# A change to a kernel

A Trainium2 kernel in raw Bass. Each change is traced through the code before it is run; then its result is given, and at the end why.

## The inputs

From the reference program:

~~~python
D_MODEL = 1024
BATCH = 1
SEQ = 1024
DEPTH = 2
GRID_W = 64
CTX_LEN = 256
N_MIXERS = 2
D_RNN = 1024
RG_HEADS = 8
RG_BLOCK = D_RNN // RG_HEADS
RG_CONV = 4
RG_C = 8.0
POOL_WINDOWS = (2, 4, 8, 16)
N_POOL_GROUPS = len(POOL_WINDOWS)
POOL_GROUP = D_MODEL // N_POOL_GROUPS
D_FF = 3 * D_MODEL
FFN_CONV = 3
N_MOD = 6
N_RG_LAYERS = (DEPTH + 1) // 2
N_POOL_LAYERS = DEPTH // 2
EPS = 1e-6
kernel_name = "hybrid_rglru_pool_dit_trunk"
_drawn_inputs = setup_inputs
def setup_inputs(seed: int = 0) -> dict:
    key = jax.random.key(seed)
    ks = iter(jax.random.split(key, 32))
    f32 = jnp.float32
    def nrm(shape, scale):
        return jax.random.normal(next(ks), shape, f32) * scale
    a0 = jax.random.uniform(next(ks), (N_RG_LAYERS, 2, D_RNN), f32, 0.9, 0.999)
    return {
        "x": nrm((BATCH, SEQ, D_MODEL), 1.0),
        "c": nrm((BATCH, D_MODEL), 1.0),
        "ctx": nrm((BATCH, CTX_LEN, D_MODEL), 1.0),
        "c_ctx": nrm((D_MODEL,), 1.0),
        "ada_w": nrm((DEPTH, D_MODEL, N_MOD * D_MODEL), 0.5 * D_MODEL ** -0.5),
        "ada_b": nrm((DEPTH, N_MOD * D_MODEL), 0.01),
        "norm_pre_mix": 1.0 + nrm((DEPTH, D_MODEL), 0.05),
        "norm_post_mix": 1.0 + nrm((DEPTH, D_MODEL), 0.05),
        "norm_pre_ffn": 1.0 + nrm((DEPTH, D_MODEL), 0.05),
        "norm_post_ffn": 1.0 + nrm((DEPTH, D_MODEL), 0.05),
        "rg_w_in": nrm((N_RG_LAYERS, D_MODEL, 2 * D_RNN), D_MODEL ** -0.5),
        "rg_conv_w": nrm((N_RG_LAYERS, RG_CONV, D_RNN), RG_CONV ** -0.5),
        "rg_conv_b": nrm((N_RG_LAYERS, D_RNN), 0.01),
        "rg_gate_a_w": nrm((N_RG_LAYERS, 2, RG_HEADS, RG_BLOCK, RG_BLOCK), RG_BLOCK ** -0.5),
        "rg_gate_a_b": nrm((N_RG_LAYERS, 2, D_RNN), 0.01),
        "rg_gate_x_w": nrm((N_RG_LAYERS, 2, RG_HEADS, RG_BLOCK, RG_BLOCK), RG_BLOCK ** -0.5),
        "rg_gate_x_b": nrm((N_RG_LAYERS, 2, D_RNN), 0.01),
        "rg_lambda": jnp.log(a0) - jnp.log1p(-a0),
        "rg_w_out": nrm((N_RG_LAYERS, D_RNN, D_MODEL), D_RNN ** -0.5),
        "pool_w": nrm((N_POOL_LAYERS, N_POOL_GROUPS, POOL_GROUP, POOL_GROUP), POOL_GROUP ** -0.5),
        "pool_b": nrm((N_POOL_LAYERS, D_MODEL), 0.01),
        "pool_scale": 1.0 + nrm((N_POOL_LAYERS, D_MODEL), 0.1),
        "ffn_w_up": nrm((DEPTH, D_MODEL, 2 * D_FF), D_MODEL ** -0.5),
        "ffn_conv_w": nrm((DEPTH, FFN_CONV, D_FF), FFN_CONV ** -0.5),
        "ffn_conv_b": nrm((DEPTH, D_FF), 0.01),
        "ffn_w_down": nrm((DEPTH, D_FF, D_MODEL), D_FF ** -0.5),
    }
def setup_inputs(seed=0):
    import zlib
    import numpy as np
    out = dict(_drawn_inputs(seed))
    spreads = {}
    factors = {'ctx': 4.244,
     'norm_post_mix': 2.679,
     'norm_post_ffn': 2.917,
     'rg_conv_b': 6.093,
     'rg_gate_a_b': 39.289,
     'rg_gate_x_b': 23.543,
     'pool_b': 8.0,
     'ffn_conv_b': 8.0}
    for name, (base, spread) in spreads.items():
        noise = np.random.default_rng([zlib.crc32(name.encode()), seed]).standard_normal(out[name].shape)
        drawn = base * np.exp(spread * noise) if base else spread * noise
        out[name] = __import__('jax').numpy.asarray(drawn.astype(out[name].dtype))
    for name, factor in factors.items():
        out[name] = (out[name] * factor).astype(out[name].dtype)
    return out
~~~

## The kernel

This version passes the check below. Parts that the changes do not touch are left out, as marked.

~~~python
from contextlib import ExitStack
import concourse.bass as bass
from concourse import mybir
P = 128
D = 1024
T = 1024
NC_ = 256
KT = D // P
HF = 512
NH = 8
FJ = 3 * D // P
GW = 64
# ... lines 13 to 38 left out
def build_trunk(nc, xT, ctxT, params, ada, wA, wB, wC, gatew, poolw, poolcnt, ident_in, outT):
    with ExitStack() as top:
# ... lines 41 to 44 left out
        def overlay(*plan):
            with ExitStack() as scope:
                out = []
                for n, item in enumerate(plan):
                    if isinstance(item, tuple):
                        out.append(sb(*item, scope=scope))
                    else:
                        sb(f"gap_{plan[-1][0]}_{n}", [P, int(item * 256)], scope=scope)
            return out
        WC_lo, F_lo, F_lo_last = overlay(
# ... lines 55 to 80 left out
        H_hi, H_lo = overlay(("H_hi", [P, KT, T], F32R), ("H_lo", [P, KT, T], F32R))
        ada_first, ctx_x, ctx_sq, diag_c = overlay(
            ("ada_first", [P, ADA0, D]), ("ctx_x", [P, KT, NC_]), ("ctx_sq", [P, KT, NC_]), ("diag_c", [P, 2, P]))
        rec, u, RA0, Hc_hi, Hc_lo, RA1, IB0, IB1, TH0, TH1, gw = overlay(
# ... lines 85 to 88 left out
        quad, red = overlay(128 + 1 / 128, ("quad", [P, 4, D]), ("red", [P, 4, P]))
        ada_part, = overlay(132, ("ada_part", [P, 2, KT, P]))
        X, = overlay(64, ("X", [P, KT, T]))
        T2_hi, T2_lo, T3_hi, T3_lo, T1_hi, T1_lo = overlay(
            64, *((f"T{n}_{part}", [P, KT // 2, HF], F32R) for n in (2, 3, 1) for part in ("hi", "lo")))
        T2_raw, = overlay(72, ("T2_raw", [P, KT // 2, HF]))
        T3_raw, = overlay(88, ("T3_raw", [P, KT // 2, HF]))
        T1_raw, = overlay(104, ("T1_raw", [P, KT // 2, HF]))
        Ub, V, F_hi, t1, U2, So_hi, So_lo, E = overlay(
            112, ("Ub", [P, T + 2]), ("V", [P, T]), ("F_hi", [P, T], F32R), ("t1", [P, HF]), ("U2", [P, HF]),
            ("So_hi", [P, 3 * HF], F32R), ("So_lo", [P, 3 * HF], F32R), ("E", [P, KT, P]))
        So_raw, = overlay(134 + 1 / 128, ("So_raw", [P, 3 * HF]))
        acc1, = overlay(124 + 1 / 128, ("acc1", [P, T]))
# ... lines 102 to 107 stand in the diff
        T_raw = ([T1_raw[:, k] for k in range(4)], [T2_raw[:, k] for k in range(4)],
                 [T3_raw[:, k] for k in range(4)], [V[:, 0:HF], V[:, HF:T], acc1[:, 0:HF], acc1[:, HF:T]])
        OPS = {"11": (W_hi["A"], W_lo["A"], 0), "12": (W_hi["A"], W_lo["A"], HF),
               "S3": (W_hi["B"], W_lo["B"], 0), "22": (W_hi["B"], W_lo["B"], HF),
               "S1": (So_hi, So_lo, 0), "S2": (So_hi, So_lo, HF), "S4": (So_hi, So_lo, 2 * HF)}
        AGAINST = {"11": (H_hi[:, 0:4, 0:HF], H_lo[:, 0:4, 0:HF]), "12": (H_hi[:, 4:8, 0:HF], H_lo[:, 4:8, 0:HF]),
                   "S4": (H_hi[:, 4:8, HF:T], H_lo[:, 4:8, HF:T]), "22": (T_hi[3], T_lo[3]),
# ... lines 115 to 133 left out
        ZT_hi, ZT_lo = overlay(("ZT_hi", [P, KT, T], F32R), ("ZT_lo", [P, KT, T], F32R))
        band, cnt1, edge = overlay(96, ("band", [P, BAND_AT[-1]], F32R), ("cnt1", [P, T]),
                                   ("edge", [P, len(WINDOWS), 2, GW]))
        pool_w, spare = overlay(128 + 1 / 128, ("pool_w", [P, 2, D]), ("spare", [P, 2 * D], F32R))
        cc, cnt_row = overlay(145 + 1 / 128, ("cc", [P, 3, len(WINDOWS) * KT]), ("cnt_row", [P, P]))
        cnt3, = overlay(120 + 1 / 128, ("cnt3", [P, T]))
        cnt = (raw["C"][:], cnt1[:], Ub[:, 0:T], cnt3[:])
        ps = top.enter_context(nc.psum_tensor("ps", [P, 8, 512], F32))
# ... lines 142 to 162 left out
        ada_out, ada_added, coef_ready = sem("ada_out"), sem("ada_added"), sem("coef_ready")
        sq_made, sum_even, sum_odd = ([sem(f"{n}{h}") for h in range(2)] for n in ("sq_made", "sum_even", "sum_odd"))
        sum_both, sum_last = ([sem(f"{n}{h}") for h in range(2)] for n in ("sum_both", "sum_last"))
        ssq_done, rms_made = ([sem(f"{n}{h}") for h in range(2)] for n in ("ssq_done", "rms_made"))
# ... lines 167 to 188 left out
        cdiag_step, pool_evac, pool_biased = sem("cnt_diag_made"), sem("pool_evac"), sem("pool_biased")
# ... lines 190 to 198 left out
        def hs(h):
            return slice(h * HF, h * HF + HF)
# ... lines 201 to 205 left out
            return H_BASE[1] + GATED.index((h, k)) + 1
        FILL = {0: 0, 1: 2, 3: 4}
        AFFINE_BASE = {0: 0, 1: 8, 3: 16}
        BOX_TILES = (6, 7, 4, 5, 2, 3, 0, 1) + tuple(range(KT))
        def cnt_diag(n):
# ... lines 211 to 221 stand in the diff
        def evens_to(q, h):
            return sum(chain_end(n, h) - 1 if form(n, h) == "chain" else 3 for n in range(q))
        def odds_to(q, h):
            return adds_to(q, h, 0, 2)
        def both_to(q, h):
            return adds_to(q, h, 0, 1)
        def trees_to(q, h):
            return sum(form(n, h) == "tree" for n in range(q))
# ... lines 230 to 235 stand in the diff
        def square_cols(q, h, p):
            src, at = square_slot(q, h, p)
            return src[:, at:at + HF]
        def ssq_bank(q, h):
            return 2 if q in (3, 7) else 6 + h if q == 4 else 4 + h
        def rb_bank(q, h):
            return 3 if q in (3, 7) and h == 0 else 6 + h
        def wait_h(eng, fill, h, k):
            eng.wait_ge(h_ready[k % 2], 8 * (fill // 2) + 4 * h + k // 2 + 1)
# ... lines 245 to 389 left out
        def _(pe):
            def product(s, w_cols, pieces, first=True, last=True):
                for w, part in ((W_hi[s], 0), (W_hi[s], 1), (W_lo[s], 0)):
                    for out, hi, lo in pieces:
                        mm = pe.matmul(out, w[:, w_cols:w_cols + P], (hi, lo)[part],
                                       start=first and w is W_hi[s] and part == 0,
                                       stop=last and w is W_lo[s])
                return mm
            def piece(banks, hi, lo, k, h):
                return banks[:, h], hi[:, k, hs(h)], lo[:, k, hs(h)]
# ... lines 400 to 404 left out
            def first_units(fill, units, h, context=None):
                for s, n, banks in units:
                    pe.wait_ge(w_ready[s], n + 1)
                    for k in range(KT):
                        wait_h(pe, fill, h, k)
                        pieces = [piece(banks, H_hi, H_lo, k, h)]
                        if context is not None and h == 1 and s == "A":
# ... lines 412 to 421 left out
            def column_sums(q, h, src, at, first, last):
                for t in range(4):
                    mm = pe.matmul(ps[:, ssq_bank(q, h), 4 * h + t:4 * h + t + 1], src[:, at + t * P:at + t * P + P],
                                   ones[:, 0:1], start=first and t == 0, stop=last and t == 3)
                if last:
                    mm.then_inc(ssq_done[h], 1)
            def square_sums(q, h):
                last, total = square_slot(q, h, KT - 1), square_slot(q, h, 0)
                kind = form(q, h)
                if kind == "chain":
                    end = chain_end(q, h)
                    if q == 2:
                        for p in range(end, KT):
                            pe.wait_ge(sq_made[h], 8 * q + p + 1)
                            column_sums(q, h, *square_slot(q, h, p), p == end, False)
                    pe.wait_ge(sum_even[h], evens_to(q + 1, h))
                    column_sums(q, h, *total, q != 2 or end == KT, q == 2 or end == KT)
# ... lines 439 to 457 stand in the diff
                    mm = pe.matmul(ps[:, rb_bank(q, h), t * P:t * P + P],
                                   rstd[:, 4 * h + t:4 * h + t + 1].to_broadcast([P, P]), ident[:],
                                   start=True, stop=True)
                mm.then_inc(rb_done[h], 1)
            def norm(q, h):
                square_sums(q, h)
                spread(q, h)
# ... lines 465 to 489 left out
            norm(0, 0)
            norm(0, 1)
            def head(hd, last=False):
# ... lines 493 to 499 left out
                for gi in range(4):
                    if gi == 0:
                        pe.wait_ge(rec_evac, hd + 1)
                    elif gi == 1:
# ... lines 504 to 507 left out
                    for out, src in ((ps[:, b, 0:NC_], u[:, 0:NC_]), (ps[:, b + 1], u[:, LAT:LAT + HF]),
                                     (ps[:, b + 2], u[:, LAT + HF:TA])):
# ... lines 510 to 551 left out
            for m in range(KT):
# ... lines 553 to 555 left out
                for k in range(KT):
# ... lines 557 to 561 left out
                    if (m, k) == (1, 3):
                        square_sums(1, 0)
                    if (m, k) == (1, 7):
                        spread(1, 0)
                    if (m, k) == (5, 5):
                        square_sums(2, 0)
                    if (m, k) == (6, 1):
                        spread(2, 0)
# ... lines 570 to 572 left out
            def down(L, j):
# ... lines 574 to 577 left out
                for m in range(KT):
# ... lines 579 to 583 left out
                    elif m < 2:
# ... lines 585 to 587 left out
                    elif m == 2:
# ... lines 589 to 594 left out
            def down_last(L):
# ... lines 596 to 598 left out
                def half_tile(n, last):
                    h, m = divmod(n, KT)
                    s, hi, lo = ("A", W_hi["B"], W_lo["B"]) if last else ("C", F_hi, F_lo_last)
                    return product(s, m * P, [(ps[:, bank[n % 6]], hi[:, hs(h)], lo[:, hs(h)])], not last, last)
# ... lines 603 to 614 left out
                for n in range(6, 2 * KT):
                    if n == KT:
                        pe.wait_ge(last_ready, 2 * L + 2)
                    pe.wait_ge(d_added, 8 * (c - 1) + n - 5)
                    half_tile(n, False)
# ... lines 620 to 628 stand in the diff
            def quarter(name, t, first=False):
                hi, lo, at = OPS[name]
                right = AGAINST[name]
                pe.wait_ge(op_ready, ready_at(name, t, first))
                for k in range(KT // 2):
                    if first and name == "22":
                        pe.wait_ge(t4_lo, 4 * (t // UP) + k + 1)
                    elif first and name in MADE_ORDER[:3]:
                        pe.wait_ge(t_lo, 12 * (t // UP) + 4 * MADE_ORDER.index(name) + k + 1)
                    for w, part in ((hi, 0), (hi, 1), (lo, 0)):
                        mm = pe.matmul(ps[:, OUT[name]], w[:, at + k * P:at + k * P + P], right[part][:, k],
                                       start=k == 0 and w is hi and part == 0,
                                       stop=k == KT // 2 - 1 and w is lo)
# ... lines 642 to 664 left out
            def first_pair(L, h):
# ... lines 666 to 669 left out
                for (s, banks), k in order:
# ... lines 671 to 673 left out
                    if (L, h, s) == (0, 0, "A"):
                        if k == 0:
                            pe.wait_ge(y_evac, KT + 5)
                        if k == 3:
                            square_sums(1, 1)
                        if k == 7:
                            spread(1, 1)
                    mm = product(s, k * P, [piece(banks, H_hi, H_lo, k, h)], k == 0, k == KT - 1)
                    if h == 1 and k == KT - 1:
# ... lines 683 to 689 stand in the diff
                if L == 0:
                    pe.wait_ge(u_evac, 1)
                    pe.wait_ge(cols_full, 16)
                    pe.matmul(ps[:, 0, 8:8 + 4 * KT], cnt_row[0:4 * KT], ident[0:4 * KT, 0:4 * KT],
                              start=True, stop=True).then_inc(cols_made, 1)
# ... lines 695 to 704 left out
            norm(4, 0)
            def z_tile(i):
                b = 2 * (i % 3)
                if i == 0:
                    pe.wait_ge(poolw_full, 16)
                if i >= 3:
                    pe.wait_ge(zt_lo, i - 2)
                for g in range(4):
                    if i % 4 == 0:
                        pe.wait_ge(tile_affine, 2 * i + 2 * g + 2)
                    for k in range(2):
                        c = (g % 2) * 512 + k * 256
                        mm = pe.matmul(ps[:, b + g // 2, (g % 2) * 256:(g % 2) * 256 + 256],
                                       Y[:, 2 * g + k, i * P:i * P + P], pool_w[:, g // 2, c:c + 256],
                                       start=k == 0, stop=k == 1)
                mm.then_inc(z_done, 1)
            def window_sums(n):
# ... lines 722 to 742 left out
                        continue
                    at = BAND_AT[g] + (r0 - first) * GW
                    for z in (ZT_hi, ZT_lo):
                        pe.matmul(out[:, (r0 - 8 * h) * GW:(r1 - 8 * h) * GW], z[:, i, mt * P:mt * P + P],
                                  band[:, at:at + (r1 - r0) * GW], start=False, stop=False)
# ... lines 748 to 768 stand in the diff
        def _(act):
            A = act.activation
            def round_hi(s, n):
                act.wait_ge(raw_full[s], 16 * n + 16)
                if not (isinstance(n, int) and n == 0):
# ... lines 774 to 781 left out
            def round_op(name, L, j):
# ... lines 783 to 794 left out
                        act.wait_ge(unit_done[s], N_STD + 2 * L + 2)
                    else:
                        act.wait_ge(op_done, done_at(name, t - 1))
                A(dst[:, at:at + HF], src[:, src_at:src_at + HF], ACT.Copy).then_inc(op_hi, 1)
            def square(q, h, p, src, scale=1.0, bias=0.0):
# ... lines 800 to 810 stand in the diff
                elif p >= 4:
                    act.wait_ge((sum_even, sum_odd)[p % 2][h], (evens_to, odds_to)[p % 2](q, h) + p // 2 - 1)
                A(square_cols(q, h, p), src, ACT.Square, scale=scale, bias=bias).then_inc(sq_made[h], 1)
            def norm_root(q, h):
                act.wait_ge(ssq_done[h], q + 1)
                A(rms[:, 4 * h:4 * h + 4], ps[:, ssq_bank(q, h), 4 * h:4 * h + 4], ACT.Sqrt, scale=1.0 / D,
                  bias=eps[:, 0:1]).then_inc(rms_made[h], 1)
# ... lines 818 to 844 left out
            norm_root(0, 0)
            round_hi("B", 0)
            norm_root(0, 1)
            act.wait_ge(caffine, KT)
            A(Hc_hi[:], ctx_x[:], ACT.Copy).then_inc(chi, 1)
            act.wait_ge(coef_ready, 1)
# ... lines 851 to 924 left out
                A(Y[:, m, hs(0)], ps[:, m], ACT.Copy).then_inc(y_evac, 1)
                if m == 1:
                    round_hi("B", NH + 4)
            def squares_x(q, i, h, ms):
# ... lines 929 to 944 stand in the diff
            for m in range(KT):
                s, n = "AB"[m % 2], NH + REPEATED + m // 2
                act.wait_ge(unit_done[s], n + 1)
                if m < KT - 1:
                    round_hi(s, n + 1)
                if m == 5:
                    fill_ffn(0, 0, (0, 1))
                if m == 6:
                    fill_ffn(0, 0, (4, 5))
# ... lines 954 to 956 left out
                if m == KT - 1:
                    fill_ffn(0, 0, (6, 7))
# ... lines 959 to 961 left out
                if m == 0:
                    norm_root(1, 0)
                if m in (1, 2, 3):
                    squares_x(2, 0, 0, ((0, 1), (2, 3, 4), (5, 6, 7))[m - 1])
                if m == 4:
                    norm_root(2, 0)
                if m == 5:
                    fill_ffn(0, 0, (2, 3))
            norm_root(1, 1)
            act.wait_ge(out0_done, KT)
            round_down(0, 0)
            squares_x(2, 0, 1, range(KT))
            norm_root(2, 1)
            fill_ffn(0, 1)
# ... lines 976 to 1060 left out
            def ffn(L):
                q = 3 + 4 * L
                ffn_first(L)
                ffn_step(L, 2)
                with act.Fori(3, FJ - 1) as j:
                    ffn_step(L, j)
                ffn_step(L, FJ - 1)
# ... lines 1068 to 1076 stand in the diff
                    act.wait_ge(x_scaled, 32 + 8 * h + k + 1)
                    A(Y[:, k, hs(h)], Y[:, k, hs(h)], ACT.Identity, bias=M[:, 48 + k:49 + k])\
                        .then_inc(tile_affine, 1)
# ... lines 1080 to 1094 stand in the diff
            for s in "AB":
                act.wait_ge(raw_full[s], 16 * (N_STD + FJ) + 16)
                A(W_hi[s][:], raw[s][:], ACT.Copy).then_inc(w_hi[s], 1)
            for n in range(2 * KT):
                h, mt = n // KT, BOX_TILES[n]
                act.wait_ge(pool_evac, n + 1)
# ... lines 1101 to 1110 stand in the diff
            TT = pool.tensor_tensor
            def lo_of_unit(s, n):
                pool.wait_ge(w_hi[s], n + 1)
                TT(W_lo[s][:], raw[s][:], W_hi[s][:].bitcast(F32), ALU.subtract).then_inc(w_ready[s], 1)
            def lo_of_odd(i, h, ks=range(1, KT, 2)):
# ... lines 1116 to 1119 left out
            def odd_sum(q, h, p):
                pool.wait_ge(sq_made[h], 8 * q + p + 1)
                if p > 3:
                    pool.wait_ge(sum_odd[h], odds_to(q, h) + p // 2 - 1)
                to = square_cols(q, h, 1)
                TT(to, to, square_cols(q, h, p), ALU.add).then_inc(sum_odd[h], 1)
            def odd_sums(q, h):
                for p in (3, 5):
                    odd_sum(q, h, p)
# ... lines 1129 to 1136 left out
            def add_odd(i, h, ms):
                for m in ms:
                    if i == 0 and h == 0:
                        pool.wait_ge(res_full[m // 2], 16)
                    if i % 2:
                        pool.wait_ge((x_full, res_full)[h][m // 2], 16 * (i // 2 + 2))
                    pool.wait_ge(y_scaled, 16 * i + 8 * h + m + 1)
                    TT(X[:, m, hs(h)], X[:, m, hs(h)], Y[:, m, hs(h)], ALU.add).then_inc(x_new[1], 1)
            def combine(name, L, j):
                t, n = step_at(L, j), N_STD + FJ * L + j
                A1, A2, B1, B2 = (raw[s][:, hs(h)] for s in "AB" for h in range(2))
                S1_, S2_, S4_ = (So_raw[:, i * HF:i * HF + HF] for i in range(3))
# ... lines 1149 to 1151 left out
                if before is None:
                    pool.wait_ge(raw_full["B"], 16 * n + 16)
                    pool.wait_ge(raw_full["A"], 16 * n + 16)
                else:
                    pool.wait_ge(made, made_at(before, t))
# ... lines 1157 to 1176 stand in the diff
                    pool.memset(Ub[:, 0:1], 0.0)
                    pool.memset(Ub[:, T + 1:T + 2], 0.0)
                lo_of_odd(1 + 2 * L, h)
            pool.memset(ones[:], 1.0).then_inc(memset_done, 1)
            pool.memset(eps[:], EPS).then_inc(memset_done, 1)
            pool.memset(s_exp[:], 0.0).then_inc(memset_done, 1)
            odd_sums(0, 0)
            odd_sums(0, 1)
# ... lines 1185 to 1229 left out
            add_odd(0, 0, (1, 3))
            lo_of_unit("A", NH + 6)
            add_odd(0, 0, (5, 7))
# ... lines 1233 to 1241 left out
            add_odd(0, 1, (1, 3, 5, 7))
            fill_ffn(0, 1)
            def lo_of_op(name, L, j):
                t = step_at(L, j)
                hi, lo, at = OPS[name]
                if name in ("S1", "S2", "S4"):
                    src = So_raw[:, at:at + HF]
                    if name != "S4":
                        pool.wait_ge(made, made_at("S2" if name == "S1" else "S4", t))
                else:
                    src = raw["A" if name[0] == "1" else "B"][:, at:at + HF]
                pool.wait_ge(op_hi, ready_at(name, t, isinstance(j, int) and j == 2))
                TT(lo[:, at:at + HF], src, hi[:, at:at + HF].bitcast(F32), ALU.subtract).then_inc(op_ready, 1)
# ... lines 1255 to 1297 left out
                for name in READY_ORDER[2:]:
                    lo_of_op(name, L, j + 1)
            def ffn(L):
                ffn_first(L)
                ffn_step(L, 2)
# ... lines 1303 to 1312 stand in the diff
                pool.wait_ge(band_step, 2 * g + 1)
                pool.affine_select(edge[:, g], edge[:, g], [[-GW, 2], [-1, GW]], ALU.is_ge, 0.0, base=w // 2,
                                   channel_multiplier=1).then_inc(band_step, 1)
                pool.wait_ge(band_step, 2 * g + 2)
                pool.affine_select(edge[:, g], edge[:, g], [[GW, 2], [1, GW]], ALU.is_ge, 0.0, base=w // 2 - 1,
                                   channel_multiplier=-1).then_inc(band_step, 1)
            pool.wait_ge(band_step, 9)
# ... lines 1320 to 1325 stand in the diff
                TT(rows[:, 1:w], edge[:, g, 0:1].to_broadcast([P, w - 1, GW]),
                   edge[:, g, 1:2].to_broadcast([P, w - 1, GW]), ALU.add).then_inc(band_ready, 1)
            pool.wait_ge(cols_ready, 1)
            def count_diagonal(n):
                h, g = n // 4, BOX_TILES[2 * n] // 2
# ... lines 1331 to 1335 left out
                   cc[:, 0, 8 * g + 4 * h:8 * g + 4 * h + 4].unsqueeze(2).to_broadcast([P, 4, P]), ALU.mult)\
                    .then_inc(cdiag_step, 1)
            for n in range(6):
                count_diagonal(n)
            for s in "AB":
# ... lines 1341 to 1352 stand in the diff
            def even_sum(q, h, p):
                dve.wait_ge(sq_made[h], 8 * q + p + 1)
                if p > 2:
                    dve.wait_ge(sum_even[h], evens_to(q, h) + p // 2 - 1)
                to = square_cols(q, h, 0)
                TT(to, to, square_cols(q, h, p), ALU.add).then_inc(sum_even[h], 1)
            def merge_sums(q, h):
                total, odd = square_cols(q, h, 0), square_cols(q, h, 1)
# ... lines 1361 to 1370 stand in the diff
                    if p > 1:
                        dve.wait_ge(sum_even[h], evens_to(q, h) + p - 1)
                    to = square_cols(q, h, 0)
                    TT(to, to, square_cols(q, h, p), ALU.add).then_inc(sum_even[h], 1)
            def even_sums(q, h):
# ... lines 1376 to 1381 stand in the diff
                if q:
                    dve.wait_ge(rb_done[h], q)
                dve.reciprocal(rstd[:, c], rms[:, c]).then_inc(rstd_made[h], 1)
            def ada_sum(p, i):
                dve.wait_ge(ada_out, NH + 1 + p)
# ... lines 1387 to 1391 left out
            def ada_quad(hd):
                dve.wait_ge(quad_full, 16 * hd + 16)
                dve.wait_ge(gate_evac, 4 * hd + 4)
                total = ps[:, 5, :].rearrange("p (u m) -> p u m", u=4)
                for k in range(KT):
                    rows, s_k = quad[:, :, k * P:k * P + P], silu_c[:, k, 0:1]
                    if k == 0:
                        TS(total, rows, s_k, None, ALU.mult).then_inc(quad_step, 1)
                        continue
                    dve.wait_ge(quad_step, 7 * hd + k)
                    if k < KT - 1:
                        STT(total, rows, s_k, total, ALU.mult, ALU.add).then_inc(quad_step, 1)
                    else:
                        dve.wait_ge(ada_out, hd + 1)
                        STT(red[:], rows, s_k, total, ALU.mult, ALU.add).then_inc(red_made, 4)
# ... lines 1407 to 1419 left out
            def scale_tiles(i, q, h, src, fill=True, ks=range(KT)):
                dve.wait_ge(rb_done[h], q + 1)
                for k in ks:
                    STT(Y[:, k, hs(h)], src[:, k, hs(h)], cA[:, i, k:k + 1], ps[:, rb_bank(q, h)],
                        ALU.mult, ALU.mult).then_inc(x_scaled, 1)
                    if fill and k % 2:
# ... lines 1426 to 1430 left out
            def gate_tiles(i, q, h, ms):
                dve.wait_ge(rb_done[h], q + 1)
                for m in ms:
                    STT(Y[:, m, hs(h)], Y[:, m, hs(h)], cG[:, i, m:m + 1], ps[:, rb_bank(q, h)],
                        ALU.mult, ALU.mult).then_inc(y_scaled, 1)
                    if m % 2:
                        if i == 0 and h == 0:
                            dve.wait_ge(res_full[m // 2], 16)
                        if i % 2:
                            dve.wait_ge((x_full, res_full)[h][m // 2], 16 * (i // 2 + 2))
# ... lines 1441 to 1471 stand in the diff
                scale_tiles(i + 1, q + 1, 1, X, fill)
            dve.wait_ge(softplus_step, 2)
            TS(sp[:, 2], sp[:, 1], 1.0, None, ALU.add).then_inc(softplus_step, 1)
            dve.wait_ge(softplus_step, 4)
            TS(sp[:, 4], sp[:, 2], -1.0, None, ALU.add).then_inc(softplus_step, 1)
# ... lines 1477 to 1526 left out
            STT(cAc[:], Mc[:, 8:16], 1.0, col("npre_mix", 0, 8), ALU.add, ALU.mult).then_inc(coef_ready, 1)
            norm_scale(0, 0)
            dve.wait_ge(coef_ready, 1)
# ... lines 1530 to 1533 left out
            norm_scale(0, 1)
# ... lines 1535 to 1547 left out
            def scans(hd, d, iu=iu_made):
# ... lines 1549 to 1552 left out
                dve.wait_ge(iu, n if iu is iu_made else 1)
# ... lines 1554 to 1571 left out
            def head(hd, last=False):
# ... lines 1573 to 1578 left out
                if last:
# ... lines 1580 to 1582 left out
                    gates(0, 0, 0).then_inc(coef_ready, 1)
# ... lines 1584 to 1599 left out
            chain_sums(1, 0, range(1, KT))
            add_ada_bias(ps[:, 7, 0:4], ADA0 + 4 * (NH - 1), 4, NH + 1)
            dve.wait_ge(ada_added, NH + 1)
            gates(1, 0, 1).then_inc(coef_ready, 1)
            norm_scale(1, 0)
            ada_sum(0, 1)
            dve.wait_ge(coef_ready, 2)
            gate_tiles(0, 1, 0, range(KT))
            chain_sums(2, 0, range(1, KT))
            chain_sums(1, 1, range(1, 4))
            norm_scale(2, 0)
            chain_sums(1, 1, (4,))
            scale_tiles(1, 2, 0, X, ks=range(6))
            chain_sums(1, 1, (5, 6))
            scale_tiles(1, 2, 0, X, ks=(6, 7))
            dve.wait_ge(sq_made[1], 16)
            dve.tensor_copy(Y[:, KT - 1, hs(1)], ps[:, 3]).then_inc(y_evac, 1)
            norm_scale(1, 1)
            ada_sum(0, 0)
            dve.wait_ge(y_evac, 2 * KT)
            gate_tiles(0, 1, 1, range(KT))
            chain_sums(2, 1, range(1, chain_end(2, 1)))
            norm_scale(2, 1)
# ... lines 1623 to 1631 left out
            def later_coefs():
# ... lines 1633 to 1638 left out
                gates(3, 1, 1).then_inc(coef_ready, 1)
                dve.wait_ge(coef_ready, 4)
# ... lines 1641 to 1644 left out
            def add_down_last(L):
                i, q = 1 + 2 * L, 3 + 4 * L
                for n in range(2 * KT):
                    h, m = divmod(n, KT)
                    dve.wait_ge(d_done, 8 * (FJ * (L + 1) - 2) + n + 1)
                    TT(Y[:, m, hs(h)], Y[:, m, hs(h)], ps[:, (6, 7, 0, 1, 4, 5)[n % 6]], ALU.add)\
                        .then_inc(d_added, 1)
                    if n == 3 and L == 0:
# ... lines 1653 to 1669 stand in the diff
                dve.wait_ge(affine_made, AFFINE_BASE[i] + 8)
                def minus(out, x, y):
                    return TT(out, x, y, ALU.subtract)
                for k in range(half):
                    minus(T_raw[0][k], Y[:, k, hs(1)], Y[:, k, hs(0)]).then_inc(t_raw, 1)
# ... lines 1675 to 1747 left out
            def ffn_step(L, j):
# ... lines 1749 to 1752 left out
                u_0, u_1 = Ub[:, 1:HF + 1], Ub[:, HF + 1:T + 1]
# ... lines 1754 to 1804 left out
            next_stream(3, 1, False, z_lo)
            for i in range(2, KT):
                z_lo(i)
            for n in range(2 * KT):
                h, mt = n // KT, BOX_TILES[n]
                if n < KT and n % 2 == 0:
                    dve.wait_ge(cnt_full[mt // 2], 16)
                dve.wait_ge(pool_mm, n + 1)
                TT(Y[:, mt, hs(h)], ps[:, n % 4], cnt[mt // 2][:, hs(h)], ALU.mult).then_inc(pool_evac, 1)
                if n in (4, 6, 8):
# ... lines 1815 to 1828 stand in the diff
def kernel(**inputs):
    import numpy as np
    import concourse.bacc as bacc
    from concourse.bass_utils import run_bass_kernel_spmd as run
# ... lines 1833 to 1863 left out
    aps = [nc.dram_tensor(k, v.shape, F32, kind="ExternalInput").ap() for k, v in arrays.items()]
    out = nc.dram_tensor("outT", (P, KT, T), F32, kind="ExternalOutput").ap()
# ... lines 1866 to 1868 left out
~~~

## The check

Each version is built for the chip and then run in the instruction-level simulator with its race detector on. The run must end, and the outputs must be finite and agree with the reference within bounds. A version can fail by a data race, a semaphore race, a deadlock, NaN or inf, wrong values, a read of memory that it has not written, or a refusal by the build. The simulator fills memory that was never written with NaN and refuses most reads of bytes that still belong to an earlier tile.

## Change 1, to the kernel above

~~~diff
--- before.py
+++ after.py
@@ -102,6 +102,8 @@
         E_first, = overlay(128 + 1 / 128, ("E_first", [P, KT, P]))
         sq2, = overlay(96, ("sq2", [P, KT, HF]))
         sq1, = overlay(112, ("sq1", [P, KT, HF]))
+        sq4, = overlay(96, ("sq4", [P, 4, HF]))
+        sq6, = overlay(128 + 1 / 128, ("sq6", [P, 4, HF]))
         acc = (V, acc1)
         T_hi = (T1_hi[:], T2_hi[:], T3_hi[:], H_hi[:, 0:KT // 2, HF:T])
         T_lo = (T1_lo[:], T2_lo[:], T3_lo[:], H_lo[:, 0:KT // 2, HF:T])
@@ -211,11 +213,9 @@
             b = n % 6
             return (W_hi["C"][:], spare[:, 0:D], spare[:, D:2 * D])[b // 2][:, b % 2 * HF:b % 2 * HF + HF]
         def form(q, h):
-            if q in (1, 2):
-                return "chain"
-            return "tree" if q == 0 or q % 2 and h == 0 else "late" if q % 2 else "early"
+            return "chain" if q == 1 or q and q % 2 == 0 else "tree"
         def adds_to(q, h, chain, pairs, tree=0):
-            each = {"chain": chain, "tree": pairs + tree, "late": pairs, "early": pairs}
+            each = {"chain": chain, "tree": pairs + tree}
             return sum(each[form(n, h)] for n in range(q))
         def chain_end(q, h):
             return KT - q if q in (1, 2) and h == 1 else KT
@@ -230,6 +230,8 @@
         def square_slot(q, h, p):
             if q in (1, 2):
                 return (sq1, sq2)[q - 1][:, p], 0
+            if q in (4, 6) and h == 0:
+                return (sq4, sq6)[q // 2 - 2][:, (p - 1) % 3 + 1 if p else 0], 0
             if q % 2 == 0 and q:
                 return (acc + tuple(S))[p % 4], p // 4 * HF
             return acc[p] if p < 2 else S[p % 2], h * HF
@@ -439,19 +441,9 @@
                     if q == 1 and end < KT:
                         pe.wait_ge(sq_made[h], 8 * q + KT)
                         column_sums(q, h, *last, False, True)
-                elif kind == "tree":
+                else:
                     pe.wait_ge(sum_last[h], trees_to(q + 1, h))
                     column_sums(q, h, *total, True, True)
-                elif kind == "late":
-                    pe.wait_ge(sum_both[h], both_to(q + 1, h))
-                    column_sums(q, h, *total, True, False)
-                    pe.wait_ge(sq_made[h], 8 * q + 8)
-                    column_sums(q, h, *last, False, True)
-                else:
-                    pe.wait_ge(sq_made[h], 8 * q + 8)
-                    column_sums(q, h, *last, True, False)
-                    pe.wait_ge(sum_both[h], both_to(q + 1, h))
-                    column_sums(q, h, *total, False, True)
             def spread(q, h):
                 pe.wait_ge(rstd_made[h], q + 1)
                 for t in range(4):
@@ -620,9 +612,9 @@
                     half_tile(n, True).then_inc(d_done, 1)
                     if n == 7 and L == 0:
                         ada_columns(4 * NH + 2 * FJ, 2, ps[:, 3, 0:2])
-                    if n == 10:
+                    if n == 9:
                         square_sums(q, 0)
-                    if n == 12:
+                    if n == 11:
                         spread(q, 0)
                 square_sums(q, 1)
                 spread(q, 1)
@@ -683,7 +675,7 @@
                         mm.then_inc(unit_done[s], 1)
             def ffn(L):
                 for h in range(2):
-                    if L or h:
+                    if h:
                         norm(2 + 4 * L, h)
                     first_pair(L, h)
                 unit("A", N_STD + 2 * L + 1, AB23)
@@ -748,21 +740,20 @@
                 for i in own:
                     mm = less_count(ZT_lo, i, start=False, stop=i == own[-1])
                 mm.then_inc(pool_mm, 1)
-            for i in range(2):
+            for i in range(4):
                 z_tile(i)
-            square_sums(4, 1)
-            z_tile(2)
-            spread(4, 1)
-            z_tile(3)
+            norm(4, 1)
             for i in range(4, KT):
                 z_tile(i)
             for n in range(2 * KT):
                 window_sums(n)
+                if n == 9:
+                    square_sums(5, 0)
                 if n == 10:
-                    square_sums(5, 0)
-                if n == 12:
                     spread(5, 0)
+            square_sums(6, 0)
             square_sums(5, 1)
+            spread(6, 0)
             spread(5, 1)
             ffn(1)
         @block.scalar
@@ -800,11 +791,11 @@
                 if q in (1, 2):
                     if h == 1 and p == 0:
                         act.wait_ge(ssq_done[0], q + 1)
-                elif q % 2 == 0 and q:
-                    if h == 1:
-                        act.wait_ge(ssq_done[0], q + 1)
-                    else:
-                        act.wait_ge(ssq_done[p // 4], q)
+                elif q in (4, 6):
+                    if h == 1 and p == 0:
+                        act.wait_ge(ssq_done[1], q)
+                    if h == 0 and p > 3:
+                        act.wait_ge(sum_even[0], evens_to(q, 0) + p - 3)
                 elif p < 2:
                     if q:
                         act.wait_ge(ssq_done[1], q)
@@ -929,16 +920,6 @@
                 for m in ms:
                     wait_new(act, i, h, m)
                     square(q, h, m, X[:, m, hs(h)])
-            def next_stream(q, i, fill):
-                squares_x(q + 1, i, 0, range(KT))
-                norm_root(q + 1, 0)
-                squares_x(q + 1, i, 1, range(4))
-                if fill is not None:
-                    fill(0)
-                squares_x(q + 1, i, 1, range(4, KT))
-                norm_root(q + 1, 1)
-                if fill is not None:
-                    fill(1)
             def fill_ffn(L, h, ks=range(KT)):
                 act.wait_ge(coef_ready, 2 + 2 * L)
                 fill_h(1 + 2 * L, L, 1, h, ks)
@@ -1068,9 +1049,12 @@
                 for n in range(2 * KT):
                     act.wait_ge(d_added, 8 * (FJ * (L + 1) - 2) + n + 1)
                     square(q, n // KT, n % KT, Y[:, n % KT, hs(n // KT)])
-                    if n == 11:
+                    if n == 9:
                         norm_root(q, 0)
-                norm_root(q, 1)
+                    if n in (13, 14) and L == 0:
+                        squares_x(4, 1, 0, (2 * n - 26, 2 * n - 25))
+                if L:
+                    norm_root(q, 1)
             ffn(0)
             def affine(h):
                 for k in range(KT):
@@ -1080,15 +1064,19 @@
             def z_hi(i):
                 act.wait_ge(z_done, i + 1)
                 A(ZT_hi[:, i], flat((AB01, AB23, AB45)[i % 3]), ACT.Copy).then_inc(zt_hi, 1)
-            def pool_start(h):
-                if h == 0:
-                    act.wait_ge(coef_ready, 4)
-                    affine(0)
-                else:
-                    for i in range(3):
-                        z_hi(i)
-                    affine(1)
-            next_stream(3, 1, pool_start)
+            squares_x(4, 1, 0, range(4, KT))
+            norm_root(3, 1)
+            norm_root(4, 0)
+            act.wait_ge(coef_ready, 4)
+            squares_x(4, 1, 1, (0, 1))
+            affine(0)
+            squares_x(4, 1, 1, (2, 3))
+            z_hi(0)
+            squares_x(4, 1, 1, range(4, KT))
+            norm_root(4, 1)
+            z_hi(1)
+            z_hi(2)
+            affine(1)
             for i in range(3, KT):
                 z_hi(i)
             act.wait_ge(d_done, 8 * FJ)
@@ -1101,10 +1089,18 @@
                 square(5, h, n % KT, Y[:, mt, hs(h)], col("pool_scale", mt), pbs[:, mt:mt + 1])
                 A(Y[:, mt, hs(h)], Y[:, mt, hs(h)], ACT.Identity, scale=col("pool_scale", mt),
                   bias=pbs[:, mt:mt + 1]).then_inc(pool_biased, 1)
-                if n == 11:
+                if n == 9:
                     norm_root(5, 0)
+                if n in (12, 13):
+                    squares_x(6, 2, 0, (2 * n - 24, 2 * n - 23))
+                if n == 14:
+                    squares_x(6, 2, 0, range(4, KT))
+            norm_root(6, 0)
             norm_root(5, 1)
-            next_stream(5, 2, lambda h: fill_ffn(1, h))
+            fill_ffn(1, 0)
+            squares_x(6, 2, 1, range(KT))
+            norm_root(6, 1)
+            fill_ffn(1, 1)
             ffn(1)
         @block.gpsimd
         def _(pool):
@@ -1157,20 +1153,6 @@
                 if name != "S3" and not (isinstance(t, int) and t == 1):
                     pool.wait_ge(op_done, done_at(name, t - 1))
                 TT(dst, a, b, op).then_inc(made, 1)
-            def next_stream(q, i, lo):
-                add_odd(i, 0, (1, 3, 5))
-                odd_sum(q + 1, 0, 3)
-                add_odd(i, 0, (7,))
-                odd_sum(q + 1, 0, 5)
-                add_odd(i, 1, (1, 3))
-                if lo:
-                    lo(0)
-                add_odd(i, 1, (5,))
-                odd_sum(q + 1, 1, 3)
-                add_odd(i, 1, (7,))
-                odd_sum(q + 1, 1, 5)
-                if lo:
-                    lo(1)
             def fill_ffn(L, h):
                 if h == 1 - L:
                     pool.wait_ge(ssq_done[1], 2)
@@ -1303,10 +1285,14 @@
                 with pool.Fori(3, FJ - 1) as j:
                     ffn_step(L, j)
                 ffn_step(L, FJ - 1)
-                for h in range(2):
-                    odd_sums(3 + 4 * L, h)
+                q, i = 3 + 4 * L, 1 + 2 * L
+                odd_sums(q, 0)
+                odd_sum(q, 1, 3)
+                add_odd(i, 0, (1, 3))
+                odd_sum(q, 1, 5)
+                add_odd(i, 0, (5, 7))
+                add_odd(i, 1, (1, 3, 5, 7))
             ffn(0)
-            next_stream(3, 1, None)
             pool.wait_ge(ada_out, NH + 1 + FJ)
             pool.memset(edge[:], 1.0).then_inc(band_step, 1)
             for g, w in enumerate(WINDOWS):
@@ -1320,6 +1306,7 @@
             pool.memset(edge[GW:P, :, 0], 0.0)
             pool.memset(edge[0:GW, :, 1], 0.0).then_inc(band_step, 1)
             pool.wait_ge(band_step, 10)
+            pool.wait_ge(ssq_done[0], 5)
             for g, w in enumerate(WINDOWS):
                 rows = band[:, BAND_AT[g]:BAND_AT[g + 1]].rearrange("p (r c) -> p r c", c=GW)
                 TT(rows[:, 0:w + 1:w], edge[:, g], edge[:, g], ALU.mult).then_inc(band_ready, 1)
@@ -1341,12 +1328,15 @@
                 lo_of_unit(s, N_STD + 2)
             for n in (6, 7):
                 count_diagonal(n)
-            for h in range(2):
-                odd_sums(5, h)
-            next_stream(5, 2, lambda h: fill_ffn(1, h))
+            odd_sums(5, 0)
+            add_odd(2, 0, (1,))
+            odd_sum(5, 1, 3)
+            add_odd(2, 0, (3, 5, 7))
+            odd_sum(5, 1, 5)
+            fill_ffn(1, 0)
+            add_odd(2, 1, (1, 3, 5, 7))
+            fill_ffn(1, 1)
             ffn(1)
-            add_odd(3, 0, (1, 3, 5, 7))
-            add_odd(3, 1, (1, 3, 5, 7))
         @block.vector
         def _(dve):
             TT, STT, TS = dve.tensor_tensor, dve.scalar_tensor_tensor, dve.tensor_scalar
@@ -1361,10 +1351,11 @@
                 dve.wait_ge(sum_even[h], evens_to(q, h) + 3)
                 dve.wait_ge(sum_odd[h], odds_to(q, h) + 2)
                 TT(total, total, odd, ALU.add).then_inc(sum_both[h], 1)
-                if form(q, h) == "tree":
-                    dve.wait_ge(sum_both[h], both_to(q, h) + 1)
-                    dve.wait_ge(sq_made[h], 8 * q + 8)
-                    TT(total, total, square_cols(q, h, KT - 1), ALU.add).then_inc(sum_last[h], 1)
+            def last_sum(q, h):
+                total = square_cols(q, h, 0)
+                dve.wait_ge(sum_both[h], both_to(q, h) + 1)
+                dve.wait_ge(sq_made[h], 8 * q + 8)
+                TT(total, total, square_cols(q, h, KT - 1), ALU.add).then_inc(sum_last[h], 1)
             def chain_sums(q, h, ps_):
                 for p in ps_:
                     dve.wait_ge(sq_made[h], 8 * q + p + 1)
@@ -1376,6 +1367,7 @@
                 for p in range(2, KT, 2):
                     even_sum(q, h, p)
                 merge_sums(q, h)
+                last_sum(q, h)
             def norm_scale(q, h):
                 c = slice(4 * h, 4 * h + 4)
                 dve.wait_ge(rms_made[h], q + 1)
@@ -1441,31 +1433,12 @@
                         dve.wait_ge(y_scaled, 16 * i + 8 * h + m)
                         TT(X[:, m - 1, hs(h)], X[:, m - 1, hs(h)], Y[:, m - 1, hs(h)], ALU.add)\
                             .then_inc(x_new[0], 1)
-            def last_gates(q, i):
-                even_sum(q, 1, 6)
-                merge_sums(q, 1)
-                gate_tiles(i, q, 0, (4, 5))
-                norm_scale(q, 1)
-                gate_tiles(i, q, 0, (6, 7))
             def next_stream(q, i, fill, late=None):
-                even_sum(q + 1, 0, 2)
-                even_sum(q + 1, 0, 4)
-                if q == 5:
-                    dve.wait_ge(pool_biased, 2 * KT)
-                gate_tiles(i, q, 1, (0, 1))
-                even_sum(q + 1, 0, 6)
-                merge_sums(q + 1, 0)
-                gate_tiles(i, q, 1, (2, 3))
-                norm_scale(q + 1, 0)
                 scale_tiles(i + 1, q + 1, 0, X, fill)
-                gate_tiles(i, q, 1, (4, 5))
-                even_sum(q + 1, 1, 2)
-                gate_tiles(i, q, 1, (6, 7))
-                even_sum(q + 1, 1, 4)
-                even_sum(q + 1, 1, 6)
-                merge_sums(q + 1, 1)
+                gate_tiles(i, q, 1, range(4 if late else 0, KT))
                 if late:
                     late(0)
+                chain_sums(q + 1, 1, range(1, KT))
                 norm_scale(q + 1, 1)
                 if late:
                     late(1)
@@ -1653,17 +1626,31 @@
                         ada_sum(FJ - 1, 1)
                     if n == 9 and L == 0:
                         later_coefs()
-                    if n in (4, 6, 8):
-                        even_sum(q, 0, n - 2)
+                    if n in (3, 5, 7):
+                        even_sum(q, 0, n - 1)
+                    if n == 7:
+                        merge_sums(q, 0)
                     if n == 8:
-                        merge_sums(q, 0)
-                    if n == 12:
-                        norm_scale(q, 0)
+                        last_sum(q, 0)
                     if n in (11, 13):
                         even_sum(q, 1, n - 9)
-                    if n in (13, 14):
-                        gate_tiles(i, q, 0, range(2 * n - 26, 2 * n - 24))
-                last_gates(q, i)
+                    if n == 11:
+                        norm_scale(q, 0)
+                    if n >= 12 and (L == 0 or n < 14):
+                        gate_tiles(i, q, 0, (2 * n - 24, 2 * n - 23))
+                even_sum(q, 1, 6)
+                merge_sums(q, 1)
+                last_sum(q, 1)
+                if L == 0:
+                    chain_sums(4, 0, range(1, 4))
+                    norm_scale(q, 1)
+                    chain_sums(4, 0, range(4, KT))
+                    gate_tiles(i, q, 1, (0, 1))
+                    norm_scale(4, 0)
+                    gate_tiles(i, q, 1, (2, 3))
+                else:
+                    gate_tiles(i, q, 0, range(4, KT))
+                    norm_scale(q, 1)
             def right_raws(L):
                 i, a, half = 1 + 2 * L, 48 * L + 24, KT // 2
                 dve.wait_ge(x_scaled, 16 * i + 16)
@@ -1815,14 +1802,28 @@
                     even_sum(5, 0, n - 2)
                 if n == 8:
                     merge_sums(5, 0)
+                    last_sum(5, 0)
+                if n == 10:
+                    norm_scale(5, 0)
                 if n in (11, 13):
                     even_sum(5, 1, n - 9)
+                if n == 11:
+                    dve.wait_ge(pool_biased, KT)
+                    gate_tiles(2, 5, 0, (0, 1))
                 if n == 12:
-                    norm_scale(5, 0)
-                if n in (13, 14):
-                    dve.wait_ge(pool_biased, KT)
-                    gate_tiles(2, 5, 0, range(2 * n - 26, 2 * n - 24))
-            last_gates(5, 2)
+                    gate_tiles(2, 5, 0, range(2, 6))
+                if n == 13:
+                    gate_tiles(2, 5, 0, (6, 7))
+                    chain_sums(6, 0, (1,))
+                if n == 14:
+                    chain_sums(6, 0, range(2, 6))
+            chain_sums(6, 0, (6, 7))
+            even_sum(5, 1, 6)
+            merge_sums(5, 1)
+            last_sum(5, 1)
+            norm_scale(6, 0)
+            norm_scale(5, 1)
+            dve.wait_ge(pool_biased, 2 * KT)
             next_stream(5, 2, True)
             ffn(1)
             gate_tiles(3, 7, 1, range(KT))
~~~

### Trace

1. The diff in order.
   - `sq4` at 96 KiB and `sq6` at 128+1/128 KiB are new, `[P, 4, HF]` each.
   - `form` makes q = 1, 2, 4, 6 chains and q = 0, 3, 5, 7 trees; `adds_to` loses two kinds.
   - `square_slot` sends (4,0) and (6,0) to slot 0 for p = 0, else slot (p-1)%3+1.
   - PE `square_sums` loses "late" and "early". In the last down phase the sums move to n = 9 and the spread to n = 11. The h = 0 norm leaves `ffn(1)`, `norm(4,1)` follows z_tile(3), and (6,0) is interleaved with (5,1).
   - ACT `square` has new waits on `ssq_done[1]` and `sum_even[0]`. `next_stream` is unrolled in both places, with squares of stream 4 or 6 moved into the preceding loops.
   - Pool `next_stream` is unrolled, and the band build waits for `ssq_done[0]` at 5.
   - DVE splits `last_sum` from `merge_sums`, shortens `next_stream`, and reorders the loops and their tails.

2. Who else owns the new bytes? One unit is 1 KiB. T2 and T3 hi/lo fill 64 to 96, so T1_hi is 96 to 104, exactly `sq4`. PE's last reads of T1_hi precede the last down tiles in its queue, and ACT writes `sq4` only after `d_added` for n = 13. Band holds 3+5+9+17 = 34 rows of 64 fp32, 8.5 KiB from 96, so it also covers `sq4`. The added `pool.wait_ge(ssq_done[0], 5)` holds the band build until the (4,0) column sums finish. `edge` lies above 108 KiB, outside `sq4`, so its earlier memsets are harmless.

3. `sq6` equals `pool_w`, 8 KiB at 128+1/128. ACT first writes it at pool n = 12, after all eight `z_hi` waits on `z_done`, so the last PE read of `pool_w` is complete.

4. Is the rotating slot wait the right size? p = 4 takes slot 1, last used by p = 1, whose add is the first, and the wait asks base+1. p = 7 takes slot 1, last used by p = 4, whose add is the fourth, and the wait asks base+4. Counts are exact against overwriting, so no race arises there.

5. Base values for q = 4, h = 0: `evens_to(4, 0)` = 3 (q=0 tree) + 7 (q=1 chain, end 8) + 7 (q=2) + 3 (q=3 tree) = 20. The adds agree: q = 1 and 2 run `range(1, KT)` on h = 0, and trees add p = 2, 4, 6. ACT's waits for (4,0) are therefore 21, 22, 23, 24 for p = 4, 5, 6, 7.

6. Last down loop, L = 0, q = 3, run by hand.
   - DVE n = 3, 5, 7 does even sums p = 2, 4, 6. ACT has made those squares at n = 2, 4, 6, and its waits at p = 4 and 6 are met by DVE n = 3 and 5.
   - DVE n = 8 merges and does `last_sum`, needing ACT n = 7. PE sums after tile 9, ACT takes the root after n = 9, DVE scales at n = 11, and PE spreads after tile 11.
   - DVE gates pairs (0,1) to (6,7) at n = 12 to 15. ACT squares (0,1) at n = 13 and (2,3) at n = 14. Pool adds X tiles 1 and 3 before `odd_sum(q, 1, 5)`, so ACT n = 15, which waits for that sum, also proceeds. This part flows.

7. The tails after this loop. DVE for L = 0 issues the rest of the (3,1) tree and then:
   `chain_sums(4, 0, range(1, 4))`
   `norm_scale(q, 1)`
   `chain_sums(4, 0, range(4, KT))`.
   ACT for L = 0 skips `norm_root(q, 1)` inside the loop function, because it now stands under `if L:`, and then issues:
   `squares_x(4, 1, 0, range(4, KT))`
   `norm_root(3, 1)`
   `norm_root(4, 0)`.
   Question: do these two orders interlock?

8. Values. After q = 3, `sum_even[0]` is 20. DVE's adds p = 1, 2, 3 need squares p = 0 to 3, made at ACT n = 13 and 14, and bring it to 23. DVE then reaches `norm_scale(3, 1)`, whose first line is `dve.wait_ge(rms_made[h], q + 1)`, that is `rms_made[1]` at 4. Its producers so far are `norm_root(0,1)`, `(1,1)` and `(2,1)`, so it holds 3. The fourth comes only from `norm_root(3, 1)`.

9. ACT: p = 4 asks 21, met; p = 5 asks 22, met; p = 6 asks 23, met; p = 7 asks `evens_to(4, 0) + 7 - 3` = 24. The 24th increment is the chain add of p = 4, in `chain_sums(4, 0, range(4, KT))`, which DVE issues after `norm_scale(3, 1)`. ACT's `norm_root(3, 1)` is queued after the p = 7 square. The Trainium skill, on PSUM, says the ScalarE and VectorE queues are strict FIFO, so neither passes its blocked wait.

10. Could another engine supply the missing count? `sum_even[0]` is incremented only in DVE's `even_sum` and `chain_sums`. Pool increments `sum_odd`, and `rms_made` is incremented only in ACT's `norm_root`. `form(4, 0)` is "chain", and the condition `h == 0 and p > 3` holds for p = 7. No printed path avoids the wait.

11. The pool-side tail, briefly. DVE adds (6,0) p = 1 at n = 13 and p = 2 to 5 at n = 14 before any norm of (5,1). ACT's p = 7 of q = 6 asks base+4, given by p = 4 at n = 14. That copy of the pattern flows, but it lies after the stop.

12. PSUM: `rb_bank(6, 0)` and `rb_bank(5, 0)` are both 6. `norm_scale(6, 0)` follows all gate reads of (5,0) on DVE, which orders the overwrite.

13. Forecast: the new memory overlays are ordered, and no race or bad value is met before the end of the first feed-forward block. There ACT waits for `sum_even[0]` = 24 behind DVE, and DVE waits for `rms_made[1]` = 4 behind ACT. The cycle is fixed by queue order and occurs on every schedule, so the run should stop there.

Verdict before the run: it deadlocks (chance of passing: 3 in 100).

### Result

The version deadlocked.

~~~text
DeadlockException: Deadlock detected!
simulate(): machine quiescent with 44 timeline(s) still parked — deadlock:
  core 0 I-2443: parked on SemWait { wait: SyncWait { sync_type: semaphore, id: 174, ant_name: Some("rstd_made1"), wait_mode: sem_ge_imm, wait_value: Some(4), wait_reg: None }, receive_overhead_ns: 29 }
  core 0 I-296: parked on SemWait { wait: SyncWait { sync_type: semaphore, id: 123, ant_name: Some("w_ready_A"), wait_mode: sem_ge_imm, wait_value: Some(19), wait_reg: None }, receive_overhead_ns: 0 }
  core 0 I-4621: parked on SemWait { wait: SyncWait { sync_type: semaphore, id: 161, ant_name: Some("sum_even0"), wait_mode: sem_ge_imm, wait_value: Some(24), wait_reg: None }, receive_overhead_ns: 8 }
[cut]
~~~

## Trying a fix

Steps 7 to 9 found it: ACT is I-4621, parked on `sum_even0` at 24; PE is likely I-2443, parked in `spread(3, 1)` on `rstd_made1` at 4, which the parked DVE owes. The message is cut. The p = 4 add must precede `norm_scale(q, 1)`.

~~~diff
--- before.py
+++ after.py
@@ -1643,7 +1643,7 @@
                 last_sum(q, 1)
                 if L == 0:
-                    chain_sums(4, 0, range(1, 4))
+                    chain_sums(4, 0, range(1, 5))
                     norm_scale(q, 1)
-                    chain_sums(4, 0, range(4, KT))
+                    chain_sums(4, 0, range(5, KT))
                     gate_tiles(i, q, 1, (0, 1))
                     norm_scale(4, 0)
~~~

The p = 4 square asks only 21, so the moved add can run and bring `sum_even[0]` to 24. ACT then finishes p = 7 and reaches `norm_root(3, 1)`. All seven adds keep their order and counts, and no memory is added. The pool-side tail already adds p = 4 at n = 14. The remaining risk is a second fault in code the first run never reached, especially where waits stand in left-out lines. Chance of passing: 80 in 100.

The patched version passed the check.

The pass confirms that the cycle is gone and that no second fault follows in the simulator; the patched version was not run on a chip. The patch cures the fault and keeps the change. It adds no real constraint: `norm_scale(3, 1)` waits for ACT's `norm_root(3, 1)`, which stands behind the p = 7 square, and that square already waits for the p = 4 add. "The p = 4 add must precede" is too strong: issuing ACT's `norm_root(3, 1)` before the p = 7 square would also break the cycle.

## Why change 1 failed

The deciding rule is the code's semaphore counts together with in-order queues: two engines deadlock when each has queued the increment that the other awaits behind its own wait. The Trainium skill's PSUM page calls the ScalarE and VectorE queues strict FIFO. A chip would therefore hang too (not run). In the original kernel ACT issued `norm_root(q, 1)` before any stream 4 square.

The trace in hindsight. The forecast was right. Steps 7 to 9 decided it by setting both queues side by side with their counts. Recounted, one detail of step 6 is false: in the last down loop DVE calls `merge_sums(q, 0)` at n = 7 and only `last_sum(q, 0)` at n = 8 (the pool loop has both at n = 8). The forecast does not depend on it. The result bears out step 9 in the value at which `sum_even0` is awaited. It settles nothing about steps 11 and 12, which lie after the stop; the patched version runs through them in the simulator. The 34 band rows in step 2 rest on window sizes and `BAND_AT` in left-out lines.

To carry over. When a change reorders work or adds waits on several engines, list the queues of the engines involved with their semaphore totals. For each wait, check that nothing the awaited engine needs before it can make that increment is queued behind the wait itself, directly or through other engines. Waits for a freed slot of a small ring, as here, are one case.
